# A change to a kernel

A Trainium2 kernel in Tile. Each change is traced through the code before it is run; then its result is given, and at the end why.

## The inputs

From the reference program:

~~~python
D_MODEL = 1024
BATCH = 1
SEQ = 256
DEPTH = 1
HEAD_DIM = 64
MOBA_HEADS = 8
MOBA_BLOCK = 256
MOBA_TOPK = 3
MOBA_Q_CHUNK = 8
DSA_HEADS = 8
DSA_TOPK = 256
DSA_Q_CHUNK = 16
IDX_HEADS = 8
IDX_DIM = 64
MEM_LEN = 256
X_HEADS = 4
X_HEAD_DIM = 128
ROPE_THETA = 10000.0
RMS_EPS = 1e-6
N_BRANCH = 3
MOBA_W = MOBA_HEADS * HEAD_DIM
DSA_W = DSA_HEADS * HEAD_DIM
X_W = X_HEADS * X_HEAD_DIM
IN_SIZES = (MOBA_W, MOBA_W, MOBA_W, MOBA_W, DSA_W, DSA_W, DSA_W, DSA_W,
            IDX_HEADS * IDX_DIM, IDX_DIM, IDX_HEADS, X_W, X_W, N_BRANCH * D_MODEL)
IN_WIDTH = 4 * MOBA_W + 4 * DSA_W + IDX_HEADS * IDX_DIM + IDX_DIM + IDX_HEADS + 2 * X_W + N_BRANCH * D_MODEL
kernel_name = 'hybrid_moba_dsa_xattn_gated_block'
NEG_INF = -jnp.inf
_drawn_inputs = setup_inputs
def setup_inputs(seed: int = 0) -> dict:
    key = jax.random.key(seed)
    ks = jax.random.split(key, 12)
    f32 = jnp.float32
    nrm = lambda k, shape, s: jax.random.normal(k, shape, f32) * s
    return {
        'x': nrm(ks[0], (BATCH, SEQ, D_MODEL), 1.0),
        'mem': nrm(ks[1], (BATCH, MEM_LEN, D_MODEL), 1.0),
        'g_in': 1.0 + nrm(ks[2], (DEPTH, D_MODEL), 0.02),
        'w_in': nrm(ks[3], (DEPTH, D_MODEL, IN_WIDTH), D_MODEL ** -0.5),
        'b_merge': nrm(ks[4], (DEPTH, N_BRANCH * D_MODEL), 0.1),
        'g_mem': 1.0 + nrm(ks[5], (DEPTH, D_MODEL), 0.02),
        'w_mem_kv': nrm(ks[6], (DEPTH, D_MODEL, 2 * X_W), D_MODEL ** -0.5),
        'w_up_moba': nrm(ks[7], (DEPTH, MOBA_W, D_MODEL), MOBA_W ** -0.5),
        'w_up_dsa': nrm(ks[8], (DEPTH, DSA_W, D_MODEL), DSA_W ** -0.5),
        'w_up_cross': nrm(ks[9], (DEPTH, X_W, D_MODEL), X_W ** -0.5),
        'w_out': nrm(ks[10], (DEPTH, D_MODEL, D_MODEL), D_MODEL ** -0.5),
        'g_final': 1.0 + nrm(ks[11], (D_MODEL,), 0.02),
    }
def setup_inputs(seed=0):
    import zlib
    import numpy as np
    out = dict(_drawn_inputs(seed))
    spreads = {}
    factors = {'g_in': 5.924, 'b_merge': 8.0, 'g_mem': 8.0, 'g_final': 2.828}
    for name, (base, spread) in spreads.items():
        noise = np.random.default_rng([zlib.crc32(name.encode()), seed]).standard_normal(out[name].shape)
        drawn = base * np.exp(spread * noise) if base else spread * noise
        out[name] = __import__('jax').numpy.asarray(drawn.astype(out[name].dtype))
    for name, factor in factors.items():
        out[name] = (out[name] * factor).astype(out[name].dtype)
    return out
~~~

## The kernel

This version passes the check below.

~~~python
from collections import defaultdict
from contextlib import ExitStack
import concourse.bass as bass
import concourse.tile as tile
from concourse import mybir
from concourse._compat import with_exitstack
F32 = mybir.dt.float32
F32R = mybir.dt.float32r
AF = mybir.ActivationFunctionType
OP = mybir.AluOpType
AX = mybir.AxisListType
P = 128
S = 256
D = 1024
NK = D // P
NH = 8
HD = 64
XH = 4
TOPK = 64
EPS = 1e-6
NEG = -1e30
TAKEN = -3e38
IN_BLOCKS = [
    ("i0", [(4096, 256), (4672, 8)]),
    ("i1", [(4352, 256), (4608, 64)]),
    ("mq0", [(0, 256)]),
    ("mq1", [(256, 256)]),
    ("mk0", [(512, 256)]),
    ("mk1", [(768, 256)]),
    ("mv", [(1024, 512)]),
    ("dq0", [(2048, 256)]),
    ("dq1", [(2304, 256)]),
    ("dk0", [(2560, 256)]),
    ("dk1", [(2816, 256)]),
    ("dv", [(3072, 512)]),
    ("xq0", [(4680, 256)]),
    ("xq1", [(4936, 256)]),
    ("mg0", [(1536, 256)]),
    ("mg1", [(1792, 256)]),
    ("dg0", [(3584, 256)]),
    ("dg1", [(3840, 256)]),
    ("xg0", [(5192, 256)]),
    ("xg1", [(5448, 256)]),
] + [(f"l{b}{c}", [(5704 + 1024 * b + 256 * c, 256)]) for b in range(3) for c in range(4)]
SPLIT_AHEAD = 3
LOAD_AHEAD = 6
WRAW = 4
WARM = 9
HALVED = 3
POOL_SINES = ("mq", "mk", "dq")
POOL_SUMS = ("mk",)
CROSS = 2
MSTART = 6.5
XSTART = 1.5
DSTART = 6
STACKS = (("mq", 18, 20), ("mk", 23.5, 25), ("dq", 33, 34.5), ("dk", 35, 36.5))
def block_places(blocks, nk):
    places, at = {}, 0
    for name, parts in blocks:
        n = sum(c for _, c in parts)
        places[name] = (at, n)
        at += P * nk * n
    return places
class Steps:
    def __init__(self):
        self.steps = []
        self.side = defaultdict(list)
        self.first = {}
        self.end = {}
    def add(self, load, mm):
        self.steps.append((load, mm))
    def at(self, step, fn, *args):
        self.side[step].append((fn, args))
@with_exitstack
def hybrid_layer_kernel(
    ctx: ExitStack,
    tc: tile.TileContext,
    x: bass.AP,
    xT: bass.AP,
    memT: bass.AP,
    x0g: bass.AP,
    w_in: bass.AP,
    w_kv: bass.AP,
    w_up: bass.AP,
    w_out: bass.AP,
    g_final: bass.AP,
    consts: bass.AP,
    out: bass.AP,
):
    nc = tc.nc
    const = ctx.enter_context(tc.tile_pool(name="const", bufs=1))
    raws = ctx.enter_context(tc.tile_pool(name="raws", bufs=4))
    ws = ctx.enter_context(tc.tile_pool(name="ws", bufs=SPLIT_AHEAD + 2))
    work = ctx.enter_context(tc.tile_pool(name="work", bufs=2))
    keep = ctx.enter_context(tc.tile_pool(name="keep", bufs=1))
    psum = ctx.enter_context(tc.tile_pool(name="psum", bufs=1, space=bass.MemoryType.PSUM))
    ctx.enter_context(tc.manual_schedule(engines={mybir.EngineType.PE, mybir.EngineType.Pool}))
    in_places = block_places(IN_BLOCKS, NK)
    plan = Steps()
    at = plan.at
    def k4(nm, dt=F32):
        return keep.tile([P, 4, S], dt, name=nm, tag="t4", bufs=7)
    def v4(nm):
        return keep.tile([P, 4, S], F32, name=nm, tag="v4", bufs=2)
    cst = const.tile([P, 512], F32, name="cst")
    x_first = const.tile([P, S + 2 * NK + 24], F32, name="x_first")
    ones = const.tile([P, P], F32, name="ones")
    eps_t = const.tile([P, 1], F32, name="eps_t")
    tab = const.tile([P, 2, P], F32, name="tab")
    tabT = const.tile([P, 2, S], F32, name="tabT")
    bias_c = const.tile([P, 3 * P], F32, name="bias_c")
    iw = const.tile([P, 2, NH], F32, name="iw")
    rB = const.tile([P, S], F32, name="rB")
    mB = const.tile([P, S], F32, name="mB")
    xs_rstd = const.tile([P, 2], F32, name="xs_rstd")
    ident_r = const.tile([P, P], F32R, name="ident_r")
    x_rstd = const.tile([P, 2], F32, name="x_rstd")
    m_rstd = const.tile([P, 2], F32, name="m_rstd")
    tab0 = cst[:, 0:256].rearrange("p (t c) -> p t c", t=2)
    ident = cst[:, 256:384]
    causal = cst[:, 384:512]
    acts = {}
    def load_act(src_t, gcol, nm, pair):
        if pair == 0:
            acts[nm, "raw"] = raws.tile([P, NK, S], F32, name=f"{nm}T", tag="xr", bufs=1)
            acts[nm] = [
                keep.tile([P, NK, S], F32R, name=f"{nm}{p}", tag=f"{nm}{p}") for p in ("hi", "lo")
            ]
        hi, lo = acts[nm]
        raw = acts[nm, "raw"][:, 2 * pair : 2 * pair + 2, :]
        if nm == "x" and pair == 0:
            nc.sync.dma_start(x_first, x0g)
            load_weights(0, 0)
            nc.sync.dma_start(raw[:, 1, :], src_t[:, 1, :])
            load_weights(0, 1)
        else:
            nc.sync.dma_start(raw, src_t[:, 2 * pair : 2 * pair + 2, :])
        return lambda: split_act(raw, hi, lo, gcol, pair, nm)
    def split_act(raw, hi, lo, gcol, pair, nm):
        for j in range(2):
            k = 2 * pair + j
            g = x_first[:, S + gcol + k : S + gcol + k + 1]
            src = x_first[:, 0:S] if nm == "x" and k == 0 else raw[:, j, :]
            nc.scalar.activation(hi[:, k, :], src, AF.Copy, scale=g)
            nc.vector.scalar_tensor_tensor(
                lo[:, k, :], src, g, hi[:, k, :].bitcast(F32),
                op0=OP.mult, op1=OP.subtract,
            )
        square_sum(raw, nm, pair)
    def square_sum(raw, nm, pair):
        if pair == 0:
            acts[nm, "sq"] = work.tile([P, 2, S], F32, name=f"{nm}sq", tag="pt")
            for j in range(2):
                src = x_first[:, 0:S] if nm == "x" and j == 0 else raw[:, j, :]
                nc.gpsimd.tensor_tensor(acts[nm, "sq"][:, j, :], src, src, op=OP.mult)
        else:
            sq = work.tile([P, 2, S], F32, name=f"{nm}sq{pair}", tag="gate", bufs=3)
            nc.gpsimd.tensor_tensor(sq, raw, raw, op=OP.mult)
            nc.gpsimd.tensor_tensor(acts[nm, "sq"], acts[nm, "sq"], sq, op=OP.add)
        if pair == 3:
            sq = acts[nm, "sq"]
            nc.gpsimd.tensor_tensor(sq[:, 0, :], sq[:, 0, :], sq[:, 1, :], op=OP.add)
    def row_sums(nm):
        ps = psum.tile([P, 512], F32, name=f"{nm}ss", tag="sc", bufs=2)
        for t in range(2):
            nc.tensor.matmul(
                ps[:, t : t + 1], acts[nm, "sq"][:, 0, t * P : (t + 1) * P], ones[:, 0:1],
                start=True, stop=True,
            )
        return ps[:, 0:2]
    def rsqrt(r, ss, nm):
        v, sd, e = (work.tile([P, 2], F32, name=f"{nm}n{i}", tag=f"n{i}") for i in range(3))
        nc.vector.tensor_scalar(v, ss, 1.0 / D, EPS, op0=OP.mult, op1=OP.add)
        nc.scalar.activation(sd, v, AF.Sqrt)
        nc.vector.reciprocal(r, sd)
        nc.vector.tensor_tensor(e, r, r, op=OP.mult)
        nc.vector.tensor_tensor(e, e, v, op=OP.mult)
        nc.vector.tensor_scalar(e, e, -0.5, 1.5, op0=OP.mult, op1=OP.add)
        nc.vector.tensor_tensor(r, r, e, op=OP.mult)
    loaded, halves = {}, {}
    def load_weights(s, j=None):
        src, off, nk_all, n, k0, nk = plan.steps[s][0]
        if not j:
            loaded[s] = raws.tile([P, nk, n], F32, name=f"w{s}r", tag="wraw", bufs=WRAW)
        a, b = (0, nk) if j is None else (j, j + 1)
        v = bass.AP(
            tensor=src.tensor, offset=src.offset + off + (k0 + a) * n,
            ap=[[nk_all * n, P], [1, (b - a) * n]],
        )
        nc.sync.dma_start(loaded[s][:, a:b, :].rearrange("p k n -> p (k n)"), v)
    def split_weights(s):
        raw = loaded.pop(s)
        shape = list(raw.shape)
        hi = ws.tile(shape, F32R, name=f"w{s}h", tag="whi")
        lo = ws.tile(shape, F32R, name=f"w{s}l", tag="wlo")
        part = 1 if s < HALVED else shape[1]
        for j in range(0, shape[1], part):
            ks = slice(j, j + part)
            nc.scalar.copy(hi[:, ks, :], raw[:, ks, :])
            nc.vector.tensor_sub(lo[:, ks, :], raw[:, ks, :], hi[:, ks, :].bitcast(F32))
        halves[s] = (hi, lo)
    def product(ps, a, b, first, last):
        (ah, al), (bh, bl) = a, b
        nc.tensor.matmul(ps, ah, bh, start=first, stop=False)
        nc.tensor.matmul(ps, ah, bl, start=False, stop=False)
        nc.tensor.matmul(ps, al, bh, start=False, stop=last)
    accs = {}
    def acc_tiles(nm):
        accs[nm] = [psum.tile([P, 512], F32, name=f"{nm}ps{t}", tag="mm", bufs=4) for t in range(2)]
    def gemm(nm, act, src, place, nk=NK):
        off, n = place
        plan.first[nm] = len(plan.steps)
        for k0 in range(0, nk, 2):
            def mm(w, half, k0=k0):
                if k0 + half == 0:
                    acc_tiles(nm)
                a = act()
                for kk in (half,):
                    k = k0 + kk
                    for t in range(2):
                        tok = slice(t * P, (t + 1) * P)
                        product(
                            accs[nm][t][:, :n], (a[0](k, tok), a[1](k, tok)),
                            (w[0][:, kk, :], w[1][:, kk, :]), k == 0, k == nk - 1,
                        )
            plan.add((src, off, nk, n, k0, 2), mm)
        plan.end[nm] = len(plan.steps)
    def gemm_t(nm, act, src, place, nk=NK):
        off, n = place
        plan.first[nm] = len(plan.steps)
        for k0 in range(0, nk, 4):
            def mm(w, half, k0=k0):
                if k0 + half == 0:
                    acc_tiles(nm)
                a = act()
                for kk in (2 * half, 2 * half + 1):
                    k = k0 + kk
                    for f in range(2):
                        cols = slice(f * P, (f + 1) * P)
                        product(
                            accs[nm][f][:, :S], (w[0][:, kk, cols], w[1][:, kk, cols]),
                            (a[0](k, slice(0, S)), a[1](k, slice(0, S))), k == 0, k == nk - 1,
                        )
            plan.add((src, off, nk, n, k0, 4), mm)
        plan.end[nm] = len(plan.steps)
    def blocks_of(pair):
        return [lambda k, c, p=p: p[:, k, c] for p in pair]
    def act_x():
        return blocks_of(acts["x"])
    def act_m():
        return blocks_of(acts["e"])
    gated_y, u_split = {}, {}
    def gemm_x(*names):
        for nm in names:
            form = gemm if nm in ("i0", "i1", "mv", "dv") else gemm_t
            form(nm, act_x, w_in, in_places[nm])
    gemm_x("mv", "mq0", "mq1", "i0", "i1", "mk0", "mk1", "dq0", "dq1", "dk0", "dk1", "dv")
    for hf in range(2):
        gemm_t(f"xk{hf}", act_m, w_kv, (P * NK * 256 * hf, 256))
    gemm("xv", act_m, w_kv, (P * NK * 512, 512))
    for nm in ("xq", "mg", "dg", "xg"):
        for hf in range(2):
            gemm_t(f"{nm}{hf}", act_x, w_in, in_places[f"{nm}{hf}"])
    def logit(b, c):
        gemm_t(f"l{b}{c}", act_x, w_in, in_places[f"l{b}{c}"])
    def up(b, c):
        gemm_t(
            f"u{b}{c}", lambda: blocks_of(gated_y[b]), w_up, ((4 * b + c) * P * 4 * 256, 256), 4
        )
    for c in range(4):
        logit(0, c)
        logit(1, c)
        up(0, c)
        logit(2, c)
        up(1, c)
        up(2, c)
    end = plan.end
    def rope(z, nh, t, r, nm):
        w = nh * HD
        t1 = work.tile([P, 512], F32, name=f"{nm}t1", tag="t1")
        t2 = work.tile([P, 512], F32, name=f"{nm}t2", tag="t2")
        c = tab[:, t, 0:HD].unsqueeze(1).to_broadcast([P, nh, HD])
        s = tab[:, t, HD : 2 * HD].rearrange("p (a d) -> p a d", a=2)
        s = s.unsqueeze(1).to_broadcast([P, nh, 2, HD // 2])
        z3 = z.rearrange("p (h d) -> p h d", h=nh)
        sw = bass.AP(
            tensor=z.tensor, offset=z.offset + HD // 2,
            ap=[list(z.ap[0]), [HD, nh], [-(HD // 2), 2], [1, HD // 2]],
        )
        nc.vector.tensor_tensor(t1[:, :w].rearrange("p (h d) -> p h d", h=nh), z3, c, op=OP.mult)
        nc.vector.tensor_tensor(
            t2[:, :w].rearrange("p (h a d) -> p h a d", h=nh, a=2), sw, s, op=OP.mult
        )
        nc.gpsimd.tensor_tensor(r, t1[:, :w], t2[:, :w], op=OP.add)
    def nat_tile(nm):
        return work.tile([P, 512], F32, name=nm, tag="nat", bufs=3)
    idx = {}
    def idx_evac0():
        for t in range(2):
            idx["nat", t] = nat_tile(f"iq{t}")
            z = accs["i0"][t]
            rope(z[:, 0:256], 4, t, idx["nat", t][:, 0:256], f"i0{t}")
            nc.vector.tensor_scalar(
                iw[:, t, :], z[:, 256:264], x_rstd[:, t : t + 1], float(NH**-0.5),
                op0=OP.mult, op1=OP.mult,
            )
    def idx_evac1():
        for t in range(2):
            z = accs["i1"][t]
            rope(z[:, 0:256], 4, t, idx["nat", t][:, 256:512], f"i1{t}")
            ik = work.tile([P, HD], F32, name=f"ik{t}", tag="ik")
            rope(z[:, 256:320], 1, t, ik, f"ik{t}")
            qs = idx["qs", t] = k4(f"iqs{t}", F32R).rearrange("p a b -> p (a b)").rearrange(
                "p (h d) -> p h d", h=NH
            )
            ks = work.tile([P, 2, P], F32R, name=f"iks{t}", tag="ms")
            q3 = idx["nat", t].rearrange("p (h d) -> p h d", h=NH)
            nc.scalar.copy(qs[:, :, 0:HD], q3)
            nc.vector.tensor_sub(qs[:, :, HD:P], q3, qs[:, :, 0:HD].bitcast(F32))
            nc.scalar.copy(ks[:, 0, 0:HD], ik)
            nc.vector.tensor_sub(ks[:, 0, HD:P], ik, ks[:, 0, 0:HD].bitcast(F32))
            nc.gpsimd.tensor_copy(ks[:, 1, 0:HD], ks[:, 0, HD:P])
            nc.gpsimd.tensor_copy(ks[:, 1, HD:P], ks[:, 0, 0:HD])
            idx["ks", t] = ks
    def idx_transpose(t):
        if t == 0:
            idx["q"] = [k4(f"iqT{j}", F32R) for j in range(2)]
            idx["k"] = keep.tile([P, 2, S], F32R, name="ikT", tag="ikT")
            for nm in ("sel", "acc", "wk"):
                idx[nm] = keep.tile([P, 3 * P], F32, name=nm, tag=nm)
        tok = slice(t * P, (t + 1) * P)
        for j in range(2):
            tp = psum.tile([P, 4, P], F32R, name=f"iqt{t}{j}", tag=("tp", "y")[j], bufs=1)
            for g in range(4):
                nc.tensor.transpose(tp[:, g, :], idx["qs", t][:, 4 * j + g, :], ident_r)
            nc.scalar.copy(idx["q"][j][:, :, tok], tp)
        tp = psum.tile([P, 2, S], F32R, name=f"ikt{t}", tag="sc", bufs=2)
        for j in range(2):
            nc.tensor.transpose(tp[:, j, 0:P], idx["ks", t][:, j, :], ident_r)
        nc.vector.tensor_copy(idx["k"][:, :, tok], tp[:, :, 0:P])
    PARTS = ((0, slice(0, P)), (1, slice(P, 3 * P)))
    def scores(ps, nm, hd):
        own = slice(HD * (hd % 2), HD * (hd % 2) + HD)
        qs, ks, kl = big[nm + "q", "s"], big[nm + "k", "s"], big[nm + "k", "l"]
        for q0, c, n in ((0, 0, P), (P, P, S)):
            o, q = ps[:, c : c + n], slice(q0, q0 + P)
            nc.tensor.matmul(o, qs[:, hd, q], ks[:, hd, 0:n], start=True, stop=False)
            nc.tensor.matmul(o, qs[own, hd, q], kl[own, hd // 2, 0:n], start=False, stop=True)
    def idx_head(g):
        lg = psum.tile([P, 512], F32, name=f"lg{g}", tag="sc", bufs=2)
        q = idx["q"][g // 4][:, g % 4, :]
        for q0, q1, c, n in ((0, P, 0, P), (P, S, P, S)):
            for j in range(2):
                nc.tensor.matmul(
                    lg[:, c : c + n], q[:, q0:q1], idx["k"][:, j, 0:n], start=j == 0, stop=j == 1
                )
        rl = work.tile([P, 3 * P], F32, name=f"rl{g}", tag="ms")
        nc.scalar.activation(rl, lg[:, : 3 * P], AF.Relu, scale=HD**-0.5)
        acc = idx["acc"]
        for t, c in PARTS:
            nc.vector.scalar_tensor_tensor(
                acc[:, c], rl[:, c], iw[:, t, g : g + 1], (bias_c if g == 0 else acc)[:, c],
                op0=OP.mult, op1=OP.add,
            )
    def idx_round(r):
        src, wk = idx["acc" if r == 0 else "wk"], idx["wk"]
        m8 = [work.tile([P, 8], F32, name=f"m8_{r}{t}", tag="m8", bufs=4) for t in range(2)]
        for t, c in PARTS:
            nc.vector.max(m8[t], src[:, c])
        for t, c in PARTS:
            nc.vector.match_replace(
                out=wk[:, c], in_to_replace=m8[t], in_values=src[:, c], imm_value=TAKEN
            )
    def idx_select():
        sel = idx["sel"]
        nc.vector.tensor_scalar(sel, idx["wk"], TAKEN / 2, NEG, op0=OP.is_gt, op1=OP.mult)
        nc.vector.tensor_add(sel, sel, bias_c)
    big = {}
    def qk_evac(nm, hf):
        if hf == 0:
            big[nm] = k4(f"{nm}T")
        for f in range(2):
            nc.scalar.copy(big[nm][:, 2 * hf + f, :], accs[f"{nm}{hf}"][f][:, :S])
    def qk_swap(nm):
        sw = work.tile([P, 4, S], F32, name=f"{nm}sw", tag="sw", bufs=1)
        for p in range(0, P, 32):
            nc.sync.dma_start(sw[p : p + 32], big[nm][p ^ 32 : (p ^ 32) + 32])
        big[nm, "sw"] = sw
    def qk_rope(nm):
        q, sw = big[nm], big[nm, "sw"]
        cos, sin = (tabT[:, j, :].unsqueeze(1).to_broadcast([P, 4, S]) for j in range(2))
        engine = nc.gpsimd if nm in POOL_SINES else nc.vector
        engine.tensor_tensor(sw, sw, sin, op=OP.mult)
        nc.vector.tensor_tensor(q, q, cos, op=OP.mult)
    def qk_sum(nm):
        q = big[nm]
        adder = nc.gpsimd if nm in POOL_SUMS else nc.vector
        adder.tensor_tensor(q, q, big.pop((nm, "sw")), op=OP.add)
    def qk_stack(nm):
        y2 = raws.tile([P, NH, S], F32, name=f"{nm}y2", tag="xr", bufs=1)
        heads = y2.rearrange("p (b e) s -> p b e s", e=2)
        for e in range(2):
            for p in range(2):
                nc.sync.dma_start(
                    heads[HD * p : HD * p + HD, :, e, :], big[nm][HD * e : HD * e + HD]
                )
        big[nm, "y2"] = y2
    def q_halves(nm):
        y2 = big.pop((nm, "y2")).rearrange("p (b e) s -> p b e s", e=2)
        big[nm, "s"] = keep.tile([P, NH, S], F32R, name=f"{nm}s", tag="qs")
        qs = big[nm, "s"].rearrange("p (b e) s -> p b e s", e=2)
        for e in range(2):
            nc.scalar.copy(qs[:, :, e, :], y2[:, :, e, :])
            low = slice(HD * (1 - e), HD * (1 - e) + HD)
            nc.vector.tensor_sub(
                qs[low, :, e, :], y2[low, :, e, :], qs[low, :, e, :].bitcast(F32)
            )
    def k_halves(nm):
        y2 = big.pop((nm, "y2")).rearrange("p (b e) s -> p b e s", e=2)
        big[nm, "s"] = keep.tile([P, NH, S], F32R, name=f"{nm}s", tag="ks")
        big[nm, "l"] = k4(f"{nm}l", F32R)
        ks = big[nm, "s"].rearrange("p (b e) s -> p b e s", e=2)
        for e in range(2):
            nc.scalar.copy(ks[:, :, e, :], y2[:, :, e, :])
            own = slice(HD * e, HD * e + HD)
            nc.vector.tensor_sub(
                big[nm, "l"][own], y2[own, :, e, :], ks[own, :, e, :].bitcast(F32)
            )
    def xk_evac(hf):
        if hf == 0:
            big["xk"] = (k4("xkh", F32R), k4("xkl", F32R))
        for f in range(2):
            kh, kl = (p[:, 2 * hf + f, :] for p in big["xk"])
            sk = work.tile([P, 512], F32, name=f"xk{hf}{f}", tag="nat", bufs=3)
            nc.vector.tensor_tensor(sk[:, 0:S], accs[f"xk{hf}"][f][:, :S], mB, op=OP.mult)
            nc.scalar.copy(kh, sk[:, 0:S])
            nc.vector.tensor_sub(kl, sk[:, 0:S], kh.bitcast(F32))
    def xq_evac(hf):
        if hf == 0:
            big["xq"] = keep.tile([P, 2, 4, S], F32R, name="xqT", tag="elo")
        for f in range(2):
            z = accs[f"xq{hf}"][f][:, :S]
            qh, ql = (big["xq"][:, p, 2 * hf + f, :] for p in range(2))
            nc.scalar.copy(qh, z)
            nc.vector.tensor_sub(ql, z, qh.bitcast(F32))
    def xv_evac():
        big["xv"] = [
            k4(nm, F32R).rearrange("p a b -> p (a b)").rearrange("p (t d) -> p t d", t=2)
            for nm in ("xvh", "xvl")
        ]
        for t in range(2):
            z, r = accs["xv"][t], m_rstd[:, t : t + 1]
            vh, vl = (p[:, t, :] for p in big["xv"])
            nc.scalar.activation(vh, z, AF.Copy, scale=r)
            nc.vector.scalar_tensor_tensor(
                vl, z, r, vh.bitcast(F32), op0=OP.mult, op1=OP.subtract
            )
    def v_evac(nm, rstd):
        big[nm] = v4(f"{nm}N").rearrange("p a b -> p (a b)").rearrange("p (t d) -> p t d", t=2)
        for t in range(2):
            nc.scalar.activation(big[nm][:, t, :], accs[nm][t], AF.Copy, scale=rstd[:, t : t + 1])
    prs = {}
    def self_scores(nm, hd, bias):
        sc = psum.tile([P, 512], F32, name=f"{nm}sc{hd}", tag="sc", bufs=2)
        scores(sc, nm, hd)
        ms = work.tile([P, 3 * P], F32, name=f"{nm}ms{hd}", tag="ms")
        st = work.tile([P, 6], F32, name=f"{nm}st{hd}", tag="st", bufs=4)
        pr = work.tile([P, 4 * P], F32, name=f"{nm}pr{hd}", tag="pr", bufs=4)
        for t, c in PARTS:
            nc.vector.tensor_tensor_reduce(
                out=ms[:, c], in0=sc[:, c], in1=bias()[:, c], op0=OP.add, op1=OP.min,
                scale=-(HD**-0.5), scalar=3e38, accum_out=st[:, t : t + 1],
            )
            nc.scalar.activation(
                pr[:, c], ms[:, c], AF.Exp, bias=st[:, t : t + 1], scale=-1.0,
                accum_out=st[:, 2 + t : 3 + t],
            )
        prs[nm, hd] = (pr, st)
    def self_scale(nm, hd):
        pr, st = prs[nm, hd]
        nc.vector.reciprocal(st[:, 4:6], st[:, 2:4])
        for t, c in PARTS:
            nc.gpsimd.tensor_scalar_mul(pr[:, c], pr[:, c], st[:, 4 + t : 5 + t])
    def self_transpose(nm, hd):
        pr, _ = prs[nm, hd]
        tp = psum.tile([P, 512], F32, name=f"{nm}pt{hd}", tag="tp", bufs=1)
        for q in range(3):
            nc.tensor.transpose(tp[:, q * P : (q + 1) * P], pr[:, q * P : (q + 1) * P], ident)
        pt = work.tile([P, 4 * P], F32, name=f"{nm}ps{hd}", tag="pt")
        nc.scalar.copy(pt[:, 0 : 3 * P], tp[:, 0 : 3 * P])
        prs[nm, hd] = pt
    def self_values(nm, hd):
        pt, v = prs.pop((nm, hd)), big[nm + "v"]
        b, r0 = hd // 2, HD * (hd % 2)
        if hd == 0:
            big[nm + "y"] = k4(f"{nm}yT")
        if hd % 2 == 0:
            big[nm + "ya"] = psum.tile([P, 512], F32, name=f"{nm}ya{b}", tag="y", bufs=1)
        ya = big[nm + "ya"]
        vc = slice(hd * HD, (hd + 1) * HD)
        nc.tensor.matmul(ya[r0 : r0 + HD, 0:S], v[:, 0, vc], pt[:, 0:S], start=True, stop=False)
        nc.tensor.matmul(
            ya[r0 : r0 + HD, P:S], v[:, 1, vc], pt[:, S : 3 * P], start=False, stop=True
        )
        if hd % 2:
            nc.vector.tensor_copy(big[nm + "y"][:, b, :], ya[:, 0:S])
    def cross_scores(hd):
        sc = psum.tile([P, 2, S], F32, name=f"xsc{hd}", tag="sc", bufs=2)
        kT = [p[:, hd, :] for p in big["xk"]]
        for t in range(2):
            tok = slice(t * P, (t + 1) * P)
            product(sc[:, t, :], [big["xq"][:, p, hd, tok] for p in range(2)], kT, True, True)
        st = work.tile([P, 6], F32, name=f"xst{hd}", tag="st", bufs=4)
        nc.vector.tensor_reduce(st[:, 0:2], sc, axis=AX.X, op=OP.max, negate=True)
        nc.vector.tensor_tensor(st[:, 0:2], st[:, 0:2], xs_rstd, op=OP.mult)
        pr = work.tile([P, 4 * P], F32, name=f"xpr{hd}", tag="pr", bufs=4)
        pr3 = pr.rearrange("p (t c) -> p t c", t=2)
        for t in range(2):
            big["last_exp"] = nc.scalar.activation(
                pr3[:, t, :], sc[:, t, :], AF.Exp, bias=st[:, t : t + 1],
                scale=xs_rstd[:, t : t + 1], accum_out=st[:, 2 + t : 3 + t],
            )
        prs["x", hd] = (pr3, st)
    def cross_scale(hd):
        pr, st = prs["x", hd]
        nc.vector.reciprocal(st[:, 4:6], st[:, 2:4])
        for t in range(2):
            nc.gpsimd.tensor_scalar_mul(pr[:, t, :], pr[:, t, :], st[:, 4 + t : 5 + t])
    def cross_transpose(hd):
        pr, _ = prs["x", hd]
        tp = psum.tile([P, 512], F32, name=f"xpt{hd}", tag="tp", bufs=1)
        for k in range(2):
            for t in range(2):
                c = k * S + t * P
                nc.tensor.transpose(tp[:, c : c + P], pr[:, t, k * P : (k + 1) * P], ident)
        ph = work.tile([P, 2, S], F32R, name=f"xph{hd}", tag="pt")
        pl = work.tile([P, 2, S], F32R, name=f"xpl{hd}", tag="gate", bufs=3)
        tp3 = tp.rearrange("p (k c) -> p k c", k=2)
        nc.scalar.copy(ph, tp3)
        nc.vector.tensor_sub(pl, tp3, ph.bitcast(F32))
        prs["x", hd] = (ph, pl)
    def cross_values(hd):
        pt = prs.pop(("x", hd))
        if hd == 0:
            big["xy"] = v4("yxT")
        ya = psum.tile([P, 512], F32, name=f"xya{hd}", tag="y", bufs=1)
        fs = slice(hd * P, (hd + 1) * P)
        for k in range(2):
            product(
                ya[:, 0:S], [p[:, k, fs] for p in big["xv"]], [p[:, k, :] for p in pt],
                k == 0, k == 1,
            )
        nc.vector.tensor_copy(big["xy"][:, hd, :], ya[:, 0:S])
    def gate_norm(nm, hf):
        zn = work.tile([P, 2, S], F32, name=f"{nm}zn{hf}", tag="nat", bufs=3)
        for f in range(2):
            nc.vector.tensor_tensor(zn[:, f, :], accs[f"{nm}{hf}"][f][:, :S], rB, op=OP.mult)
        big[nm, hf] = zn
    def gate_apply(nm, b, hf, yT):
        if hf == 0:
            gated_y[b] = (k4(f"{nm}yh", F32R), k4(f"{nm}yl", F32R))
        yh, yl = gated_y[b]
        zn = big.pop((nm, hf))
        fs = slice(2 * hf, 2 * hf + 2)
        sg = work.tile([P, 2, S], F32, name=f"{nm}sg{hf}", tag="t2")
        with tc.issue_after(big["last_exp"].ins):
            nc.scalar.activation(sg, zn, AF.Sigmoid)
        nc.gpsimd.tensor_tensor(zn, zn, big[yT][:, fs, :], op=OP.mult)
        nc.vector.tensor_tensor(sg, sg, zn, op=OP.mult)
        nc.scalar.copy(yh[:, fs, :], sg)
        nc.vector.tensor_sub(yl[:, fs, :], sg, yh[:, fs, :].bitcast(F32))
    gts = {}
    def logit_evac(b, c):
        z = accs[f"l{b}{c}"]
        gt = work.tile([P, 2, S], F32, name=f"gt{b}{c}", tag="gate", bufs=3)
        for f in range(2):
            j = S + 2 * NK + 8 * b + 2 * c + f
            nc.vector.tensor_tensor(gt[:, f, :], z[f][:, :S], rB, op=OP.mult)
            nc.scalar.activation(gt[:, f, :], gt[:, f, :], AF.Sigmoid, bias=x_first[:, j : j + 1])
        gts[b, c] = gt
        if (b, c) == (2, 3):
            nc.scalar.activation(ss[:, 7:8], gt[:, 1, 0:1], AF.Sqrt)
    def up_evac(b, c):
        gt, z = gts.pop((b, c)), accs[f"u{b}{c}"]
        if (b, c) == (0, 0):
            big["u"] = keep.tile([P, NK, S], F32, name="u", tag="ehi")
        u = big["u"][:, 2 * c : 2 * c + 2, :]
        for f in range(2):
            dst = u if b == 0 else gt
            nc.vector.tensor_tensor(dst[:, f, :], z[f][:, :S], gt[:, f, :], op=OP.mult)
        if b:
            adder = nc.vector if (b, c) == (2, 3) else nc.gpsimd
            adder.tensor_tensor(u, u, gt, op=OP.add)
    def u_halves(c):
        us = k4(f"us{c}", F32R)
        u = big["u"][:, 2 * c : 2 * c + 2, :]
        nc.scalar.copy(us[:, 0:2, :], u)
        nc.vector.tensor_sub(us[:, 2:4, :], u, us[:, 0:2, :].bitcast(F32))
        u_split[c] = us
    ss = const.tile([P, 8], F32, name="ss")
    def load_tail():
        big["gf"] = gf = work.tile([P, D], F32, name="gf", tag="sw", bufs=1)
        nc.sync.dma_start(
            gf, bass.AP(tensor=g_final.tensor, offset=g_final.offset, ap=[[0, P], [1, D]])
        )
        big["xn"] = keep.tile([P, 2, D], F32, name="xn", tag="elo")
        for t in range(2):
            nc.sync.dma_start(big["xn"][:, t, :], x[t * P : (t + 1) * P, :])
    def out_acc(c, t, lo, hi):
        if lo and ("o", c, t) not in accs:
            accs["o", c, t] = psum.tile([P, 512], F32, name=f"o{c}{t}h", tag="sc", bufs=2)
        return accs["o", c, t][:, 0 : hi - lo] if lo else accs[f"o{c}"][t][:, lo:hi]
    def out_piece(c, t, q, w, lo, hi):
        us = u_split[q]
        tok = slice(t * P, (t + 1) * P)
        for kk in range(2):
            product(
                out_acc(c, t, lo, hi), (us[:, kk, tok], us[:, 2 + kk, tok]),
                (w[0][:, kk, lo:hi], w[1][:, kk, lo:hi]),
                q + kk == 0, (q, kk) == (3, 1),
            )
    def out_evac(c, t, lo, hi, col):
        xs = big["xn"][:, t, c * 512 + lo : c * 512 + hi]
        nc.vector.tensor_add(xs, out_acc(c, t, lo, hi), xs)
        junk = work.tile([P, 512], F32, name=f"junk{t}{c}{lo}", tag="t1")
        nc.scalar.activation(
            junk[:, 0 : hi - lo], xs, AF.Square, accum_out=ss[:, 4 * t + col : 4 * t + col + 1]
        )
        if c == 0:
            nc.gpsimd.tensor_tensor(xs, xs, big["gf"][:, 0:512], op=OP.mult)
    def out_partial(t, n):
        part = ss[:, 4 * t + 3 : 4 * t + 4]
        nc.vector.tensor_reduce(part, ss[:, 4 * t : 4 * t + n], axis=AX.X, op=OP.add)
        nc.vector.tensor_scalar(part, part, 1.0 / D, EPS, op0=OP.mult, op1=OP.add)
    def out_norm(t, n):
        fs = work.tile([P, 2], F32, name=f"fs{t}", tag="fs")
        nc.scalar.activation(
            fs[:, 1:2], ss[:, 4 * t + n : 4 * t + n + 1], AF.Sqrt,
            bias=ss[:, 4 * t + 3 : 4 * t + 4], scale=1.0 / D,
        )
        nc.vector.reciprocal(fs[:, 0:1], fs[:, 1:2])
        rows = out[t * P : (t + 1) * P, :]
        x0, x1 = (big["xn"][:, t, c * 512 : (c + 1) * 512] for c in range(2))
        nc.scalar.activation(x0, x0, AF.Copy, scale=fs[:, 0:1])
        nc.vector.scalar_tensor_tensor(
            x1, x1, fs[:, 0:1], big["gf"][:, 512:1024], op0=OP.mult, op1=OP.mult
        )
        nc.scalar.dma_start(rows[:, 0:512], x0)
        nc.sync.dma_start(rows[:, 512:1024], x1)
    def out_place(c, q):
        return (w_out, c * P * NK * 512, NK, 512, 2 * q, 2)
    for c in range(2):
        for q in range(2):
            def mm(w, half, c=c, q=q):
                if q + half == 0:
                    acc_tiles(f"o{c}")
                for lo, hi in ((0, 256), (256, 512)) if (c, half) == (1, 1) else ((0, 512),):
                    out_piece(c, half, q, w, lo, hi)
            plan.add(out_place(c, q), mm)
    tail_w = {}
    for c in range(2):
        for q in range(2, 4):
            def mm(w, half, c=c, q=q):
                if half:
                    return
                tail_w[c, q] = w
                out_piece(c, 0, q, w, 0, 512)
                if q == 3:
                    out_evac(c, 0, 0, 512, c)
                    if c == 0:
                        out_partial(0, 1)
                if (c, q) != (1, 3):
                    return
                out_norm(0, 1)
                for lo, hi, cc, col in ((0, 512, 0, 0), (0, 256, 1, 1), (256, 512, 1, 2)):
                    for q2 in range(2, 4):
                        out_piece(cc, 1, q2, tail_w[cc, q2], lo, hi)
                    out_evac(cc, 1, lo, hi, col)
                    if col == 1:
                        out_partial(1, 2)
                out_norm(1, 2)
            plan.add(out_place(c, q), mm)
    at(end["i0"], idx_evac0)
    at(end["i1"], idx_evac1)
    for t in range(2):
        at(end["i1"] + 2 + t, idx_transpose, t)
    s0 = end["i1"] + 4
    for g in range(NH):
        at(s0 + g / 2, idx_head, g)
    for r in range(TOPK // 8):
        at(s0 + NH // 2 + r, idx_round, r)
    at(s0 + NH // 2 + TOPK // 8, idx_select)
    for nm in ("mq", "mk", "dq", "dk"):
        for hf in range(2):
            at(end[f"{nm}{hf}"], qk_evac, nm, hf)
        at(end[f"{nm}1"] + 0.5, qk_swap, nm)
        at(end[f"{nm}1"] + 1.5, qk_rope, nm)
        at(end[f"{nm}1"] + 2.5, qk_sum, nm)
    for nm, s0, s1 in STACKS:
        at(s0, qk_stack, nm)
        at(s1, q_halves if nm[1] == "q" else k_halves, nm)
    at(end["mv"] + 0.5, v_evac, "mv", x_rstd)
    at(end["dv"], v_evac, "dv", x_rstd)
    def attend(nm, start, bias):
        for hd in range(NH):
            at(start + hd, self_scores, nm, hd, bias)
            at(start + hd + 1, self_scale, nm, hd)
            at(start + hd + 3, self_transpose, nm, hd)
            at(start + hd + 4.5, self_values, nm, hd)
    attend("m", end["mk1"] + MSTART, lambda: bias_c)
    attend("d", end["dv"] + DSTART, lambda: idx["sel"])
    def start_stats():
        rsqrt(x_rstd, row_sums("x"), "x")
        nc.vector.tensor_scalar_mul(xs_rstd, x_rstd, float(P**-0.5))
        nc.vector.tensor_copy(ident_r, ident)
        for t in range(2):
            nc.vector.tensor_scalar_mul(tab[:, t, :], tab0[:, t, :], x_rstd[:, t : t + 1])
    def make_bias():
        nc.gpsimd.memset(bias_c[:, P : 2 * P], 0.0)
        nc.gpsimd.tensor_copy(bias_c[:, 0:P], causal)
        nc.gpsimd.tensor_copy(bias_c[:, 2 * P : 3 * P], causal)
    def rstd_rows(rstd, dst, nm):
        tp = psum.tile([P, 512], F32, name=f"{nm}t", tag="sc", bufs=2)
        for t in range(2):
            nc.tensor.transpose(
                tp[:, t * P : (t + 1) * P], rstd[:, t : t + 1].to_broadcast([P, P]), ident
            )
        nc.vector.tensor_copy(dst, tp[:, 0:S])
    at(end["mv"], start_stats)
    at(end["i0"], make_bias)
    at(end["mv"] + 2, rstd_rows, x_rstd, rB, "rB")
    at(
        end["mv"] + 2.5, nc.vector.tensor_tensor, tabT, tabT,
        rB.unsqueeze(1).to_broadcast([P, 2, S]), OP.mult,
    )
    mem_split = {}
    def mem_load(pair):
        mem_split[pair] = load_act(memT, NK, "e", pair)
    for pair in range(4):
        at(plan.first["mq0"] - 2 + pair, mem_load, pair)
        at(plan.first["mq0"] + pair, lambda p=pair: mem_split[p]())
    def mem_stats():
        rsqrt(m_rstd, row_sums("e"), "e")
    at(plan.first["i0"] + 2.5, mem_stats)
    at(plan.first["i0"] + 6.5, rstd_rows, m_rstd, mB, "mB")
    for hf in range(2):
        at(end[f"xk{hf}"], xk_evac, hf)
        at(end[f"xq{hf}"], xq_evac, hf)
    at(end["xv"], xv_evac)
    s0 = end["xq1"] + XSTART
    for hd in range(XH):
        h0 = s0 + CROSS * hd
        at(h0, cross_scores, hd)
        at(h0 + 1, cross_scale, hd)
        at(h0 + 3, cross_transpose, hd)
        at(h0 + 5.5, cross_values, hd)
    for b, nm in enumerate(("mg", "dg", "xg")):
        for hf in range(2):
            e = end[f"{nm}{hf}"]
            at(e, gate_norm, nm, hf)
            at(max(e + 1, s0 + CROSS * (XH - 1) + 1.5 + 2 * b + hf), gate_apply, nm, b, hf, nm[0] + "y")
        for c in range(4):
            at(end[f"l{b}{c}"], logit_evac, b, c)
            at(end[f"u{b}{c}"], up_evac, b, c)
    for c in range(4):
        at(end[f"u2{c}"] + 0.5, u_halves, c)
    at(end["u01"], load_tail)
    nc.vector.memset(ones, 1.0)
    nc.vector.memset(eps_t, EPS)
    nc.scalar.copy(ss[:, 3:4], eps_t)
    n = len(plan.steps)
    warm = psum.tile([P, 512], F32, name="warm", tag="tp", bufs=1)
    for _ in range(WARM):
        nc.tensor.matmul(warm[:, 0:P], ones, ones, start=True, stop=True)
    first = []
    for p in range(4):
        first.append(load_act(xT, 0, "x", p))
        if 0 < p < HALVED:
            load_weights(p, 0)
            load_weights(p, 1)
        elif p:
            load_weights(p)
    nc.sync.dma_start(cst, consts[:, 0:512])
    nc.sync.dma_start(tabT.rearrange("p t c -> p (t c)"), consts[:, 512:1024])
    for s in range(4, LOAD_AHEAD):
        load_weights(s)
    for s in range(-SPLIT_AHEAD, n):
        if 0 <= s + SPLIT_AHEAD < 4:
            p = s + SPLIT_AHEAD
            first[p]()
        for fn, args in plan.side.pop(s, []):
            fn(*args)
        if LOAD_AHEAD <= s + LOAD_AHEAD < n:
            load_weights(s + LOAD_AHEAD)
        if s + SPLIT_AHEAD < n:
            split_weights(s + SPLIT_AHEAD)
        if s >= 0:
            w = halves.pop(s)
            plan.steps[s][1](w, 0)
            for fn, args in plan.side.pop(s + 0.5, []):
                fn(*args)
            plan.steps[s][1](w, 1)
    assert not plan.side
def kernel(x, mem, g_in, w_in, b_merge, g_mem, w_mem_kv, w_up_moba, w_up_dsa, w_up_cross, w_out,
           g_final):
    import numpy as np
    import concourse.bacc as bacc
    from concourse.bass_utils import run_bass_kernel_spmd
    def rows(w):
        return np.asarray(w).reshape(-1, P, w.shape[-1]).transpose(1, 0, 2)
    def blocks(w, parts):
        r = rows(w)
        return [
            np.concatenate([r[:, :, a : a + n] for a, n in p], axis=2).reshape(-1) for p in parts
        ]
    quarters = [[(256 * c, 256)] for c in range(4)]
    halves = [[(0, 512)], [(512, 512)]]
    inv = np.power(10000.0, -np.arange(32) * (2.0 / 64))
    ang = np.arange(S)[:, None] * inv[None, :]
    cos, sin = np.cos(ang), np.sin(ang)
    tab = np.concatenate([cos, cos, -sin, sin], axis=1).astype(np.float32)
    consts = np.zeros((P, 1024), np.float32)
    consts[:, 0:256] = tab.reshape(2, P, P).transpose(1, 0, 2).reshape(P, 256)
    half = np.tile(np.concatenate([-sin.T, sin.T]), (2, 1))
    consts[:, 512:1024] = np.concatenate([np.tile(cos.T, (4, 1)), half], axis=1)
    consts[:, 256:384] = np.eye(P, dtype=np.float32)
    consts[:, 384:512] = np.where(np.arange(P)[None, :] > np.arange(P)[:, None], NEG, 0.0)
    x0, m0 = np.asarray(x)[0], np.asarray(mem)[0]
    arrays = {
        "x": x0,
        "xT": rows(x0.T),
        "memT": rows(m0.T),
        "x0g": np.concatenate(
            [x0.T[0:P], np.asarray(g_in)[0].reshape(NK, P).T, np.asarray(g_mem)[0].reshape(NK, P).T,
             np.asarray(b_merge)[0].reshape(3 * NK, P).T],
            axis=1,
        ),
        "w_in": np.concatenate(blocks(np.asarray(w_in)[0], [p for _, p in IN_BLOCKS])),
        "w_kv": np.concatenate(
            blocks(np.asarray(w_mem_kv)[0], [[(0, 256)], [(256, 256)], [(512, 512)]])
        ),
        "w_up": np.concatenate(
            [b for w in (w_up_moba, w_up_dsa, w_up_cross) for b in blocks(np.asarray(w)[0], quarters)]
        ),
        "w_out": np.concatenate(blocks(np.asarray(w_out)[0], halves)),
        "g_final": np.asarray(g_final),
        "consts": consts,
    }
    arrays = {n: np.ascontiguousarray(a) for n, a in arrays.items()}
    nc = bacc.Bacc("TRN2", target_bir_lowering=False, num_devices=1)
    args = [
        nc.dram_tensor(n, a.shape, mybir.dt.from_np(a.dtype), kind="ExternalInput").ap()
        for n, a in arrays.items()
    ]
    args.append(nc.dram_tensor("out", (S, D), F32, kind="ExternalOutput").ap())
    with tile.TileContext(nc) as tc:
        hybrid_layer_kernel(tc, *args)
    r = run_bass_kernel_spmd(nc, [arrays], core_ids=[0])
    return r.results[0]["out"].reshape(1, S, D)
~~~

## The check

Each version is built for the chip and then run in the instruction-level simulator with its race detector on. The run must end, and the outputs must be finite and agree with the reference within bounds. A version can fail by a data race, a semaphore race, a deadlock, NaN or inf, wrong values, a read of memory that it has not written, or a refusal by the build. The simulator fills memory that was never written with NaN and refuses most reads of bytes that still belong to an earlier tile. Tile gives a tile its slot at its first write; tiles of one tag take their slots in the order in which the code first writes them, while other ready work may be reordered; a deadlock over slots is found when the kernel is built.

## Change 1, to the kernel above

~~~diff
--- before.py
+++ after.py
@@ -42,18 +42,19 @@
     ("xg0", [(5192, 256)]),
     ("xg1", [(5448, 256)]),
 ] + [(f"l{b}{c}", [(5704 + 1024 * b + 256 * c, 256)]) for b in range(3) for c in range(4)]
+OPENING = ("mv", "mq0", "mq1")
 SPLIT_AHEAD = 3
 LOAD_AHEAD = 6
 WRAW = 4
 WARM = 9
-HALVED = 3
+HALVED = 1
 POOL_SINES = ("mq", "mk", "dq")
 POOL_SUMS = ("mk",)
 CROSS = 2
 MSTART = 6.5
 XSTART = 1.5
 DSTART = 6
-STACKS = (("mq", 18, 20), ("mk", 23.5, 25), ("dq", 33, 34.5), ("dk", 35, 36.5))
+STACKS = (("mq", 22, 24), ("mk", 27.5, 29), ("dq", 37, 38.5), ("dk", 39, 40.5))
 def block_places(blocks, nk):
     places, at = {}, 0
     for name, parts in blocks:
@@ -161,7 +162,7 @@
             sq = acts[nm, "sq"]
             nc.gpsimd.tensor_tensor(sq[:, 0, :], sq[:, 0, :], sq[:, 1, :], op=OP.add)
     def row_sums(nm):
-        ps = psum.tile([P, 512], F32, name=f"{nm}ss", tag="sc", bufs=2)
+        ps = psum.tile([P, 512], F32, name=f"{nm}ss", tag="tp", bufs=1)
         for t in range(2):
             nc.tensor.matmul(
                 ps[:, t : t + 1], acts[nm, "sq"][:, 0, t * P : (t + 1) * P], ones[:, 0:1],
@@ -206,7 +207,10 @@
         nc.tensor.matmul(ps, al, bh, start=False, stop=last)
     accs = {}
     def acc_tiles(nm):
-        accs[nm] = [psum.tile([P, 512], F32, name=f"{nm}ps{t}", tag="mm", bufs=4) for t in range(2)]
+        tag, bufs = ("sc", 2) if nm == "mq1" else ("mm", 4)
+        accs[nm] = [
+            psum.tile([P, 512], F32, name=f"{nm}ps{t}", tag=tag, bufs=bufs) for t in range(2)
+        ]
     def gemm(nm, act, src, place, nk=NK):
         off, n = place
         plan.first[nm] = len(plan.steps)
@@ -225,15 +229,15 @@
                         )
             plan.add((src, off, nk, n, k0, 2), mm)
         plan.end[nm] = len(plan.steps)
-    def gemm_t(nm, act, src, place, nk=NK):
+    def gemm_t(nm, act, src, place, nk=NK, deep=4):
         off, n = place
         plan.first[nm] = len(plan.steps)
-        for k0 in range(0, nk, 4):
+        for k0 in range(0, nk, deep):
             def mm(w, half, k0=k0):
                 if k0 + half == 0:
                     acc_tiles(nm)
                 a = act()
-                for kk in (2 * half, 2 * half + 1):
+                for kk in range(deep // 2 * half, deep // 2 * (half + 1)):
                     k = k0 + kk
                     for f in range(2):
                         cols = slice(f * P, (f + 1) * P)
@@ -241,7 +245,7 @@
                             accs[nm][f][:, :S], (w[0][:, kk, cols], w[1][:, kk, cols]),
                             (a[0](k, slice(0, S)), a[1](k, slice(0, S))), k == 0, k == nk - 1,
                         )
-            plan.add((src, off, nk, n, k0, 4), mm)
+            plan.add((src, off, nk, n, k0, deep), mm)
         plan.end[nm] = len(plan.steps)
     def blocks_of(pair):
         return [lambda k, c, p=p: p[:, k, c] for p in pair]
@@ -254,7 +258,13 @@
         for nm in names:
             form = gemm if nm in ("i0", "i1", "mv", "dv") else gemm_t
             form(nm, act_x, w_in, in_places[nm])
-    gemm_x("mv", "mq0", "mq1", "i0", "i1", "mk0", "mk1", "dq0", "dq1", "dk0", "dk1", "dv")
+    gemm("mv", act_x, w_in, in_places["mv"])
+    for hf in range(2):
+        gemm_t(f"mq{hf}", act_x, w_in, in_places[f"mq{hf}"], deep=2)
+    plan.steps = [plan.steps[4 * b + r] for r in range(4) for b in range(3)]
+    for b, nm in enumerate(OPENING):
+        plan.first[nm], plan.end[nm] = b, 10 + b
+    gemm_x("i0", "i1", "mk0", "mk1", "dq0", "dq1", "dk0", "dk1", "dv")
     for hf in range(2):
         gemm_t(f"xk{hf}", act_m, w_kv, (P * NK * 256 * hf, 256))
     gemm("xv", act_m, w_kv, (P * NK * 512, 512))
@@ -726,7 +736,7 @@
                 tp[:, t * P : (t + 1) * P], rstd[:, t : t + 1].to_broadcast([P, P]), ident
             )
         nc.vector.tensor_copy(dst, tp[:, 0:S])
-    at(end["mv"], start_stats)
+    at(end["mv"] - 1, start_stats)
     at(end["i0"], make_bias)
     at(end["mv"] + 2, rstd_rows, x_rstd, rB, "rB")
     at(
@@ -737,12 +747,12 @@
     def mem_load(pair):
         mem_split[pair] = load_act(memT, NK, "e", pair)
     for pair in range(4):
-        at(plan.first["mq0"] - 2 + pair, mem_load, pair)
-        at(plan.first["mq0"] + pair, lambda p=pair: mem_split[p]())
+        at(plan.first["i0"] - 2 + pair, mem_load, pair)
+        at(plan.first["i0"] + pair, lambda p=pair: mem_split[p]())
     def mem_stats():
         rsqrt(m_rstd, row_sums("e"), "e")
-    at(plan.first["i0"] + 2.5, mem_stats)
-    at(plan.first["i0"] + 6.5, rstd_rows, m_rstd, mB, "mB")
+    at(plan.first["i1"] + 2.5, mem_stats)
+    at(plan.first["i1"] + 5.5, rstd_rows, m_rstd, mB, "mB")
     for hf in range(2):
         at(end[f"xk{hf}"], xk_evac, hf)
         at(end[f"xq{hf}"], xq_evac, hf)
@@ -773,21 +783,18 @@
     for _ in range(WARM):
         nc.tensor.matmul(warm[:, 0:P], ones, ones, start=True, stop=True)
     first = []
-    for p in range(4):
-        first.append(load_act(xT, 0, "x", p))
-        if 0 < p < HALVED:
-            load_weights(p, 0)
-            load_weights(p, 1)
-        elif p:
-            load_weights(p)
-    nc.sync.dma_start(cst, consts[:, 0:512])
-    nc.sync.dma_start(tabT.rearrange("p t c -> p (t c)"), consts[:, 512:1024])
-    for s in range(4, LOAD_AHEAD):
+    first.append(load_act(xT, 0, "x", 0))
+    for s in range(1, LOAD_AHEAD):
         load_weights(s)
+        if s in (2, 3, 5):
+            first.append(load_act(xT, 0, "x", len(first)))
     for s in range(-SPLIT_AHEAD, n):
-        if 0 <= s + SPLIT_AHEAD < 4:
-            p = s + SPLIT_AHEAD
+        p, rest = divmod(s + SPLIT_AHEAD, len(OPENING))
+        if p < 4 and not rest:
             first[p]()
+        if s == 2:
+            nc.sync.dma_start(cst, consts[:, 0:512])
+            nc.sync.dma_start(tabT.rearrange("p t c -> p (t c)"), consts[:, 512:1024])
         for fn, args in plan.side.pop(s, []):
             fn(*args)
         if LOAD_AHEAD <= s + LOAD_AHEAD < n:
~~~

### Trace

1. Hunks in order.
- `OPENING` added; `HALVED` 3→1 (only step 0 split per k); `STACKS` times all +4.
- `row_sums`: PSUM tag "sc" (2 slots) → "tp" (1 slot).
- `acc_tiles`: "mq1" accumulators go to "sc", the rest stay on "mm" (4).
- `gemm_t`: parameter `deep`; k range and weight tile depth follow it.
- mv, mq0, mq1 steps interleaved; `first`/`end` overwritten.
- `start_stats` one step earlier relative to `end["mv"]`.
- mem load/split, `mem_stats`, mB `rstd_rows` re-anchored; tags "xr", "pt", "gate", "tp", "sc".
- Prologue: order of x loads, weight loads, splits; `cst`/`tabT` loads moved to s == 2.

2. Step numbers. With `deep=2` each of mv, mq0, mq1 has 4 steps; new index 3r+b = old 4b+r. Last steps are 9, 10, 11, so ends 10, 11, 12 agree with `10 + b`. Then i0 12-15 (end 16), i1 16-19 (20), mk0 22, mk1 24, dq0 26, dq1 28, dk0 30, dk1 32, dv 36. Before the change the opening took 8 steps, so everything later moves +4, as `STACKS` does. Old mem anchors: load 2..5, split 4..7, stats 10.5, mB 14.5. New: load 10..13, split 12..15, stats 18.5, mB 21.5.

3. `gemm_t` with deep=2: half 0 gives `range(0,1)`, half 1 `range(1,2)`; k = k0+kk covers 0..7, start at k == 0, stop at k == 7. With deep=4: `range(0,2)`, `range(2,4)`, as before. `load_weights` reads offset `off + k0*n`, length 2·256, into a [P,2,256] tile. `up` passes 4 positionally as `nk`. The closures moved together with their load tuples. Indices are right.

4. x splits against use. `divmod(s+3, 3)` runs `first[p]` at s = -3, 0, 3, 6. Steps 3r..3r+2 read k = 2r, 2r+1, so pair p is needed from step 3p and is written at 3p−3. `first` gets four entries (initial, s = 2, 3, 5). The x "sq" tile is finished at s = 6, and `start_stats` at 9 reads it afterwards.

5. Prologue slots. Sync order: x_first, w0[0], raw k1, w0[1], w1, w2, x1, w3, x2, w4, w5, x3, then w6 (s=0), w7, cst, tabT, w8. `wraw` has 4 slots: w4 needs split(0), w5 split(1), w6 split(2), w7 split(3). Is any of these dependent on a later DMA? Splits 0..2 need only w0..w2 and `ws` slots (5 each). ScalarE order at s=0: `first[1]` (x1, loaded before w3), split(3). x3 sits behind w5, which waits only on split(1), written at s=-2. `first[3]` at s=6 is long after. split(5) at s=2 needs mm(0) to free whi slot 0, which needs x pair 0 only. No cycle.

6. First `cst` readers: `start_stats` (9; `ident`, `tab0`), `rstd_rows` (12), `make_bias` (16); `tabT` multiply at 12.5. All follow the DMA at s == 2 in code order. The warm matmuls use `ones` only.

7. "tp" slot. Users in order: `warm`, `xss` (9), `ess` (18.5), `iqt00` (22), `iqt10` (23), later heads. `xss` is read once by the first `tensor_scalar` of `rsqrt`, which needs nothing later. `ess` likewise is released before 22. Two single matmuls with `start=True, stop=True` into columns 0 and 1: the Trainium skill, "PSUM — Partial Sum Buffer", states that first_mm clears bits, not data, so column 0 survives. PE at step 9 waits on Pool's square sums, all written by s = 6.

8. "sc" slots. mq1 takes both at step 2 and holds them until `qk_evac("mq",1)` at 12. Next users: `rBt` at 12, `mBt` at 21.5, `ikt0` at 22. Order in `side[12]`: `qk_evac` is registered before `rstd_rows`, so the ScalarE copies free the slots; they need only mm(11). Nothing else asks for "sc" in steps 2..11, since `row_sums` left it. `mBt` is released by its `tensor_copy` at once. PSUM total unchanged: mm 4, sc 2, tp 1, y 1 = 8 banks.

9. "mm" slots. mv (step 0) and mq0 (step 1) hold all four. `v_evac` at 10.5 frees mv (needs `x_rstd` from 9), `qk_evac` at 11 frees mq0. i0 at 12 and i1 at 16 find slots; `idx_evac0` at 16 uses `tab` (9). mk0 at 20 needs i0's slots, freed at 16. Each accumulator has its own bank, so interleaved groups clear none of each other's bits.

10. "xr" (1 slot). x raw is last read at s=6 (`split_act`, `square_sum`). e raw is first written at 10, last read at 15. `qk_stack("mq")` at 22, halves 24; mk 27.5/29. Serial, each release earlier in code than the next write. DMAs around: `qk_swap("mq")` at 12.5 comes after `mem_load` 2 and before `mem_load` 3; it waits on the evacs at 11 and 12. ScalarE in `side[12]`: evac, then `mem_split[0]`, loaded at 10. In `side[12]` `mem_load(2)` is registered at pair 2, after `mem_split[0]` at pair 0; distinct k rows. `mem_split[p]` exists two steps before its call.

11. mq rope chain. `qk_swap` 12.5, `qk_rope` 13.5, `qk_sum` 14.5. `tabT` is scaled by `rB` at 12.5, before 13.5, and `rB` is written at 12. In `side[12.5]` the swap and the multiply are independent. "sw" is freed at 14.5, next used by mk at 24.5. Pool order: e square pair 0 (12), pair 1 (13), `sw*sin` (13.5), pairs 2, 3; `sw*sin` waits on the swap DMA and the `tabT` multiply, neither of which waits on Pool work after it: the multiply needs `rB`, from PE at 12, from `x_rstd`.

12. "pt" (2 slots), "gate" (3): `xsq` released at 9, `esq` live 12..18.5; the next "pt" tile is at 33.5. Gate squares are short-lived. `n0..n2` used at 9 and 18.5, two slots each. `esq` is complete at 15, before `mem_stats`. `m_rstd` (18.5) precedes `mBt` (21.5); `mB` and e hi/lo are first used from step 36 on.

13. "t4" (7 slots). `mqT` is allocated at 11, relative position as before (before `iqs` at 20); later timings shift uniformly by 4, so the live set matches: mqT, iqs0, iqs1, then at 22 iqT0, iqT1, mkT. SBUF sizes per tag are unchanged: wraw maximum 2·512 or 4·256 floats, i1 2·320.

14. PE neighbours at 21.5: mk0 half 0, `mBt` transposes, half 1; different banks, `m_rstd` ready from VectorE. Previously this sat at the equivalent of 18.5, near `idx_evac1`; now it precedes `ikt0`, and one "sc" slot is free regardless.

15. Weighing. No unwritten read, index error or slot cycle follows from the printed lines. The riskiest new access is `rBt` taking an "sc" slot held by mq1; it is closed by `at(end[f"{nm}{hf}"], qk_evac, nm, hf)` at step 12, registered ahead of `rstd_rows`, together with `row_sums` moving to "tp". The residual risk is a slot deadlock in the prologue sync queue, which step 5 did not find. The version is expected to pass.

Verdict before the run: it passes the check (chance of passing: 85 in 100).

### Result

The version passed the check.

## Why change 1 passed

A near version deadlocked:

~~~text
DeadlockException: Deadlock detected!
Tile xss_337 (needed by I-338, InstMatmult from kernel.py::167) is waiting for a slot of tag 'sc' of pool 'psum' (bufs=2); all of that tag's slots are held by mq1ps0_200, mq1ps1_201.
Tile w14h_403 (needed by I-405, InstTensorCopy from kernel.py::200) is waiting for a slot of tag 'whi' of pool 'ws' (bufs=5); all of that tag's slots are held by w10h_303, w11h_321, w12h_356, w13h_378, w9h_285.
Tile w18r_433 (needed by I-434, InstDMACopy from kernel.py::191) is waiting for a slot of tag 'wraw' of pool 'raws' (bufs=4); all of that tag's slots are held by w14r_319, w15r_354, w16r_376, w17r_401.
[cut]
~~~

From that version to this one:

~~~diff
--- before.py
+++ after.py
@@ -163,5 +163,5 @@
             nc.gpsimd.tensor_tensor(sq[:, 0, :], sq[:, 0, :], sq[:, 1, :], op=OP.add)
     def row_sums(nm):
-        ps = psum.tile([P, 512], F32, name=f"{nm}ss", tag="sc", bufs=2)
+        ps = psum.tile([P, 512], F32, name=f"{nm}ss", tag="tp", bufs=1)
         for t in range(2):
             nc.tensor.matmul(
~~~

The tightest place is PSUM tag "sc" with `bufs=2`. The change puts both mq1 accumulators there (`("sc", 2) if nm == "mq1"`). They are first written at step 2 and freed only by `qk_evac` at step 12, after mq1's last matmuls in step 11. `start_stats` runs at step 9, inside that span, and calls `row_sums("x")`.

The line that keeps it right is `tag="tp", bufs=1` in `row_sums`. That slot's only earlier user is `warm`.

The near version kept `tag="sc", bufs=2`. Its message shows `xss_337` waiting for "sc", held by `mq1ps0_200` and `mq1ps1_201`. PE is listed in `manual_schedule`, so the `row_sums` matmul likely blocks steps 9 to 11 behind it, which must run before mq1's slots come free. The message fits this: `w9h_285` still holds its "whi" slot, so step 9 never completed. The waits of `w14h_403` and `w18r_433` are downstream of that.

The rule comes from the code and the message: a tile cannot get a slot whose holders are released only by work queued behind its own first write. In the original kernel `row_sums` used "sc" safely, because mq1 was on "mm" and "sc" was empty at step 4. A deadlock that Tile finds while building gives no program. A chip run of the passing version: not run.

The trace in hindsight. Steps 7 and 8 decided it: mq1 holds both "sc" slots from step 2 to step 12, and "Nothing else asks for "sc" in steps 2..11, since `row_sums` left it". The near version deadlocks exactly where that clause fails. Step 15 ranked `rBt` as the riskiest access and named the `row_sums` move second; the near run points to `xss` at step 9. The pass settles the doubt left in steps 5 and 15: the prologue sync queue has no slot cycle in this build. Step 13 argued from the uniform shift of 4 steps rather than from a full count of "t4" slots; the pass bears it out.

To carry over. When a long-lived accumulator is moved to another PSUM tag and fills all its slots, list every tile of that tag first written between the accumulator's first write and its evacuation. Where PE is listed in `manual_schedule`, such a tile deadlocks if its writer stands on PE ahead of the matmuls that must finish before the slots are released.
